# A change to a kernel

A Trainium2 kernel in raw Bass. Each change is traced through the code before it is run; then its result is given, and at the end why.

## The inputs

From the reference program:

~~~python
D_MODEL = 1024
BATCH = 1
SEQ = 512
DEPTH = 2
HEAD_DIM = 64
D_MIX = D_MODEL
N_HEADS_FOX = D_MIX // (2 * HEAD_DIM)
N_HEADS_DIL = D_MIX // (2 * HEAD_DIM)
D_FOX = N_HEADS_FOX * HEAD_DIM
D_DIL = N_HEADS_DIL * HEAD_DIM
N_IN = 4 * D_FOX + N_HEADS_FOX + 4 * D_DIL
PLE_DIM = 256
ROPE_THETA = 500000.0
ROPE_DIM = HEAD_DIM // 4
DILATED_PATTERNS = ((128, 1), (512, 4), (2048, 16))
BLOCK = 128
EPS = 1e-6
NEG = -1e30
FORGET_BIAS_INIT = 3.0
CHUNK = 64
N_MEM = 256
D_MIX_2 = D_MODEL
D_A = D_MIX_2 // 2
D_B = D_MIX_2 - D_A
HGRN_KDIM = 128
HGRN_HEADS = D_A // HGRN_KDIM
HGRN_VDIM = D_A // HGRN_HEADS
POOL_WINDOWS = (2, 4, 8, 16)
POOL_GROUPS = len(POOL_WINDOWS)
POOL_CH = D_B // POOL_GROUPS
D_IN = 4 * D_A + D_B
D_FF = ((8 * D_MODEL // 3) + 127) // 128 * 128
XA_HEADS = 4
XA_HEAD_DIM = D_MODEL // XA_HEADS
_drawn_inputs = setup_inputs
def setup_inputs(seed=0):
    out = dict(first_inputs(seed))
    for name, value in second_inputs(seed + 1).items():
        if name != "x":
            out[name + "_2"] = value
    return out
def setup_inputs(seed=0):
    import zlib
    import numpy as np
    out = dict(_drawn_inputs(seed))
    spreads = {}
    factors = {'b_f': 40.952,
     'qk_norm_g': 3.672,
     'ple_norm_g': 3.472,
     'xa_norm_2': 5.451,
     'mem_norm_2': 3.752}
    for name, (base, spread) in spreads.items():
        noise = np.random.default_rng([zlib.crc32(name.encode()), seed]).standard_normal(out[name].shape)
        drawn = base * np.exp(spread * noise) if base else spread * noise
        out[name] = __import__('jax').numpy.asarray(drawn.astype(out[name].dtype))
    for name, factor in factors.items():
        out[name] = (out[name] * factor).astype(out[name].dtype)
    return out
~~~

## The kernel

This version passes the check below. Parts that the changes do not touch are left out, as marked.

~~~python
from contextlib import ExitStack
import numpy as np
import concourse.bass as bass
from concourse import mybir
F32 = mybir.dt.float32
F32R = mybir.dt.float32r
I32 = mybir.dt.int32
U8 = mybir.dt.uint8
ALU = mybir.AluOpType
ACT = mybir.ActivationFunctionType
AX = mybir.AxisListType
P = 128
DEPTH = 2
SEQ = 512
NT = SEQ // P
# ... lines 16 to 27 left out
MT = NMEM // P
DFF = 2816
DA = 512
HH = 4
LEVELS = 7
# ... lines 33 to 38 left out
NCHUNK = DFF // 256
# ... lines 40 to 44 left out
def constants():
# ... lines 46 to 61 left out
    level = np.zeros((P, LEVELS + 1, P), np.float32)
    masks = []
    for n in range(LEVELS):
# ... lines 65 to 70 left out
    level[:, LEVELS] = s <= t
    after = (s > t).astype(np.float32)
# ... lines 73 to 86 left out
        self.sem, self.base = sem, base
    def at(self, n):
        return self.sem, self.base + n
# ... lines 90 to 130 left out
class Weights:
# ... lines 132 to 177 left out
        at = ("a12", "a11", "a22", "s1", "s3", "s2", "s4").index(name)
# ... lines 179 to 226 left out
    def lo_quarter(self, dve, g, j):
        part = slice(j * 512, (j + 1) * 512)
        if j == 0:
            assert g == self.lo_next, g
            self.lo_next += 1
            dve.wait_ge(*self.hi_done.at(g + 1))
        i = dve.tensor_tensor(self.lo[g % 2][:, part], self.raw[g % 2][:, part], self.hi[g % 2][:, part], ALU.subtract)
        if j == 3:
            i.then_inc(self.lo_done.sem, 1)
# ... lines 236 to 241 left out
def split_products(pe, out, still, moving, first, last, onto=False):
# ... lines 243 to 245 left out
    return pe.matmul(out, sl, mh, start=False, stop=last, skip_group_check=onto)
def tokens_block(pe, w, g, u, half, outs, nt=NT, ready=None, before=None):
    w.ready(pe, g)
    order = [(j, t) for j in range(4) for t in range(nt)] if ready else [(j, t) for t in range(nt) for j in range(4)]
    for j, t in order:
# ... lines 251 to 255 left out
        last = split_products(pe, outs(t), [x[:, k, t * P:(t + 1) * P] for x in u], w.part(g, j * 512, 512), k == 0, k == KD - 1)
    last.then_inc(w.used.sem, 1)
def features_block(pe, w, g, u, outs, ready=None, chunk_done=None, hooks={}):
    w.ready(pe, g)
    for f, k in [(f, k) for k in range(KD) for f in range(2)] if ready else [(f, k) for f in range(2) for k in range(KD)]:
        if ready and f == 0:
            ready(pe, k)
        last = split_products(pe, outs(f), w.part(g, k * 256 + f * P, P), [x[:, k, :] for x in u], k == 0, k == KD - 1)
        if chunk_done and f == 0 and k == KD - 1:
            last.then_inc(chunk_done.sem, 1)
        if (f, k) in hooks:
            hooks[f, k](pe)
    last.then_inc(w.used.sem, 1)
class Feed:
    def __init__(self, sig, k, u=None, gain=None, opening=False):
# ... lines 271 to 301 left out
    def __init__(self, sig, k, feed, bank=7, along=True, row_bank=None, negative=False):
# ... lines 303 to 430 left out
class Residual(Stage):
    def __init__(self, sig, k, g0, u, feed, ready, aside=None, banks=(4, 5, 6, 7)):
        self.k, self.g0, self.u, self.feed, self.u_ready, self.aside, self.banks = k, g0, u, feed, ready, aside, banks
        self.first_done, self.turn, self.begun = sig("res_first", 3), None, 0
# ... lines 435 to 485 left out
    def tensor(self, pe):
        if self.turn:
            self.turn.finish(pe, self)
# ... lines 489 to 495 left out
class TurnByTiles(Stage):
# ... lines 497 to 509 left out
    def tile(self, pe, c):
# ... lines 511 to 513 left out
        if c < NT:
            pe.wait_ge(*self.rec.mixed.at(c + 1))
# ... lines 516 to 518 left out
    def finish(self, pe, out):
        for c in (0, 1, 2):
            self.tile(pe, c)
        out.tile(pe, 0, 7)
        pe.wait_ge(*self.rec.outread.at(HH))
        out.tile(pe, 1, 4)
        out.tile(pe, 0, 0)
        out.tile(pe, 0, 1)
        self.tile(pe, 3)
        out.tile(pe, 0, 2)
        out.tile(pe, 1, 5)
        out.tile(pe, 0, 3)
        for c in (6, 7, 0, 1, 2, 3):
            out.tile(pe, 1, c)
# ... lines 533 to 537 left out
class HeadScores:
    def __init__(self, sig, k, m, mask):
        self.PS, self.m, self.mask = k.PS, m, mask
        self.scored, self.shifted, self.exped, self.turned = (
            sig(f"att_{n}", t) for n, t in (("scored", NH), ("shifted", NH), ("exped", NH * NT), ("turned", NH)))
        self.tops = sig("att_tops", NH)
        self.at = [k.PS[:, 1, 384:512], k.PS[:, 2, 0:256], k.PS[:, 1, 0:384], k.PS[:, 0, 0:512]]
    def products(self, pe, h):
# ... lines 546 to 550 left out
        i.then_inc(self.scored.sem, 1)
    def add_mask(self, dve, h):
        m = self.m
        dve.wait_ge(*self.scored.at(h + 1))
# ... lines 555 to 582 left out
class PairScores:
    def __init__(self, sig, k, m, mask):
        self.PS, self.m, self.mask = k.PS, m, mask
        self.scored, self.shifted, self.exped, self.turned = (
            sig(f"att_{n}", t) for n, t in (("scored", NH), ("shifted", NH), ("exped", NH * NT), ("turned", NH)))
        self.tops = sig("att_tops", NH // 2)
    def at(self, odd, t):
        bank, a = ((2, 384), (0, 0), (2, 0), (0, 0))[t]
        return self.PS[:, bank + odd, a:a + (t + 1) * P]
# ... lines 592 to 601 left out
    def next_products(self, pe, pair):
        self.product(pe, pair, 2)
        self.product(pe, pair, 0).then_inc(self.scored.sem, 1)
    def last_products(self, pe, pair):
        pe.wait_ge(*self.tops.at(pair + 1))
        self.product(pe, pair, 1).then_inc(self.scored.sem, 1)
# ... lines 608 to 612 left out
    def mask_tops(self, dve, pair):
        dve.wait_ge(*self.scored.at(2 * pair + 1))
# ... lines 615 to 621 left out
    def mask_last(self, dve, h):
        dve.wait_ge(*self.scored.at(2 * (h // 2) + 2))
# ... lines 624 to 652 left out
class HeadsProjection(Stage):
    def __init__(self, sig, k, m, g0, u, layer, dilated, scores, opening, rows=None, u_ready=None, mixed=None, rows_free=None):
        self.k, self.m, self.g0, self.u, self.layer, self.dilated = k, m, g0, u, layer, dilated
        self.scores, self.opening, self.rows, self.u_ready, self.mixed, self.rows_free = scores, opening, rows, u_ready, mixed, rows_free
# ... lines 657 to 691 left out
    def scalar(self, act):
        k, m, w, g0 = self.k, self.m, self.k.w, self.g0
# ... lines 694 to 700 left out
        def squares(j):
            act.wait_ge(*self.z_out.at(NT * (j + 1)))
            if self.mixed and j == 0:
                act.wait_ge(*self.mixed[0].at(self.mixed[1]))
# ... lines 705 to 765 left out
        k, m, w, g0 = self.k, self.m, self.k.w, self.g0
# ... lines 767 to 848 left out
    def tensor(self, pe):
        k, m, w, g0, u = self.k, self.m, self.k.w, self.g0, self.u
# ... lines 851 to 857 left out
        def project(part, half, bank, before=None):
# ... lines 859 to 912 left out
        else:
            pe.wait_ge(*self.mixed[0].at(self.mixed[1]))
# ... lines 915 to 939 left out
class Attention(Stage):
    def __init__(self, sig, k, m, scores, proj, dest, first):
        self.k, self.m, self.scores, self.proj, self.dest, self.first, self.follower = k, m, scores, proj, dest, first, None
        self.pt_act, self.pt_dve = sig("att_ptact", NH), sig("att_ptdve", NH)
        self.out_done, self.mixed = sig("att_out", PAIRS), sig("att_mixed", PAIRS)
        self.inverse, self.spread, self.weighed = sig("att_inverse", PAIRS), sig("att_spread", PAIRS), sig("att_weighed", PAIRS)
# ... lines 946 to 980 left out
    def weigh(self, dve, pair):
        dve.wait_ge(*self.spread.at(pair + 1))
        dve.wait_ge(*self.proj.g_out.at(pair + 1))
        g = self.m.G[:, pair, :]
        dve.tensor_tensor(g, self.k.PS[:, self.SPREAD, :], g, ALU.mult).then_inc(self.weighed.sem, 1)
    def outputs(self, pe, pair):
# ... lines 987 to 989 left out
        if pair:
            pe.wait_ge(*self.mixed.at(pair))
# ... lines 992 to 998 left out
    def multiply(self, dve, pair):
        dve.wait_ge(*self.out_done.at(pair + 1))
        dve.drain()
        dve.tensor_tensor(self.m.o[pair % 2][:], self.k.PS[:, 7, :], self.m.G[:, pair, :], ALU.mult).then_inc(self.mixed.sem, 1)
    def hi_of(self, act, pair):
        act.wait_ge(*self.mixed.at(pair + 1))
# ... lines 1005 to 1020 left out
class HeadsAttention(Attention):
# ... lines 1022 to 1037 left out
    def vector(self, dve):
        for pair in range(PAIRS):
# ... lines 1040 to 1050 left out
            self.weigh(dve, pair)
# ... lines 1052 to 1055 left out
    def tensor(self, pe):
        proj = self.proj
        for pair in range(PAIRS):
# ... lines 1059 to 1075 left out
            pe.wait_ge(*(self.weighed.at(pair) if pair else proj.g_scaled.at(NT)))
# ... lines 1077 to 1081 left out
class PairAttention(Attention):
# ... lines 1083 to 1100 left out
    def vector(self, dve):
        scores = self.scores
        for pair in range(PAIRS):
            a, b = 2 * pair, 2 * pair + 1
            more = pair < PAIRS - 1
            if pair:
                self.weigh(dve, pair - 1)
# ... lines 1108 to 1125 left out
        self.weigh(dve, PAIRS - 1)
# ... lines 1127 to 1129 left out
    def next_spread(self, pe, pair):
        pe.wait_ge(*(self.mixed.at(pair) if pair else self.proj.g_scaled.at(NT)))
        self.spread_rows(pe, pair)
    def outputs(self, pe, pair):
        pe.wait_ge(*self.weighed.at(pair + 1))
# ... lines 1135 to 1210 left out
        self.k, self.m, self.g0, self.u, self.feed, self.u_ready, self.rows = k, m, g0, u, feed, u_ready, rows
# ... lines 1212 to 1263 left out
class FeedForward(Stage):
    def __init__(self, sig, k, m, g0, u, u_ready, rows, feed, incoming, T, aside=None):
        self.k, self.m, self.g0, self.u, self.u_ready, self.rows, self.feed, self.aside = k, m, g0, u, u_ready, rows, feed, aside
        self.incoming, self.T = incoming, T
        self.scaled, self.silu, self.weighed, self.gated, self.h_hi, self.h_lo = (
            sig(f"ff_{n}", NCHUNK) for n in ("scaled", "silu", "weighed", "gated", "h_hi", "h_lo"))
# ... lines 1270 to 1383 left out
    def vector(self, dve):
# ... lines 1385 to 1422 left out
        def gate_plain(c):
            w.wait_used(dve, self.gate(c))
            dve.wait_ge(*self.weighed.at(c + 1))
            dve.tensor_tensor(m.h[:], k.PS[:, 2:4, :], m.a[:], ALU.mult).then_inc(self.gated.sem, 1)
        def weigh(c):
            dve.wait_ge(*self.silu.at(c + 1))
            dve.tensor_tensor(m.a[:], m.a[:], R, ALU.mult).then_inc(self.weighed.sem, 1)
# ... lines 1430 to 1450 left out
        weigh(0)
# ... lines 1452 to 1460 left out
        weigh(1)
# ... lines 1462 to 1470 left out
        for c in range(PLAIN, NCHUNK):
# ... lines 1472 to 1486 left out
            weigh(c)
# ... lines 1488 to 1504 left out
        last = NCHUNK - 1
        if feed.u:
            add(last, 0)
            add(last, 1)
            feed.split_lo(dve, 0)
            feed.split_lo(dve, 1)
            add(last, 2)
            feed.split_lo(dve, 2)
            feed.split_lo(dve, 3)
            add(last, 3)
# ... lines 1515 to 1519 left out
        else:
            for pair in range(3):
                add(last, pair)
# ... lines 1523 to 1525 left out
            for c in (KD - 2, KD - 1):
                if c == KD - 2:
                    dve.wait_ge(*self.last_first.at(1))
                else:
                    w.wait_used(dve, self.down(last))
# ... lines 1531 to 1663 left out
class MixerProjection(Stage):
    def __init__(self, sig, k, m, g0, u, layer, u_ready, rows, ins, tables):
        self.k, self.m, self.g0, self.u, self.layer, self.u_ready, self.rows, self.ins, self.tables = (
            k, m, g0, u, layer, u_ready, rows, ins, tables)
# ... lines 1668 to 1684 left out
    def scalar(self, act):
        k, m, w, g0 = self.k, self.m, self.k.w, self.g0
# ... lines 1687 to 1719 left out
        each(m.U, 0, ACT.Copy, k.rt).then_inc(self.uread.sem, 1)
# ... lines 1721 to 1729 left out
        k, m, w, g0 = self.k, self.m, self.k.w, self.g0
# ... lines 1731 to 1767 left out
    def tensor(self, pe):
        k, m, w, g0 = self.k, self.m, self.k.w, self.g0
# ... lines 1770 to 1772 left out
        project(0, 1, 0, before=lambda pe, t: self.rows.sums(pe) if t == 1 else None)
        self.rows.turn(pe)
        project(1, 0, 4, before=lambda pe, t: pe.wait_ge(*self.rows.row_ready.at(1)) if t == 3 else None)
# ... lines 1776 to 1785 left out
        for g in range(4):
            for t in range(NT):
                out = k.PS[:, g, t * P:(t + 1) * P]
                i = pe.matmul(out, m.U[:, t, g * P:(g + 1) * P], m.band(g, 1 if t else 0), start=True, stop=t == 0)
                if t:
                    i = pe.matmul(out, m.U[:, t - 1, g * P:(g + 1) * P], m.band(g, 2), start=False, stop=True)
# ... lines 1792 to 1795 left out
class PoolAndStates(Stage):
# ... lines 1797 to 1800 left out
        self.suffix_exp, self.kp, self.dec = sig("states_suffix_exp", NT), sig("states_kp", NT - 1), sig("states_dec", 1)
        self.dec_exp, self.outer = sig("states_dec_exp", 1), sig("states_outer", 1)
    def scalar(self, act):
        k, m, uh = self.k, self.m, self.u[0]
        act.wait_ge(*self.tables.arrived.at(16))
        k.w.wait_used(act, self.proj.g0 + 9)
        act.activation(uh[:, 6, 0:P], m.after, ACT.Copy).then_inc(self.tables_hi.sem, 1)
        for h in range(HH):
            act.activation(m.Q[:, h, :], k.PS[:, 4 + h, :], ACT.Copy).then_inc(self.proj.qread.sem, 1)
        act.activation(uh[:, 4:6, :].rearrange("p a n -> p (a n)"), m.level, ACT.Copy).then_inc(self.tables_hi.sem, 1)
        for c in range(NT):
            act.wait_ge(*self.suffix.at(c + 1))
            act.activation(m.Kp[:, c, :], k.PS[:, 4 + c, :], ACT.Exp).then_inc(self.suffix_exp.sem, 1)
    def vector(self, dve):
        k, m = self.k, self.m
        dve.wait_ge(*self.proj.lf_hi.at(1))
        k.w.wait_used(dve, self.proj.g0 + 9)
        dve.tensor_tensor(self.u[1][:, 0:NT, :], m.LF[:], m.LFhi[:, :, 0:DA], ALU.subtract).then_inc(self.lf_lo.sem, 1)
        for g in range(4):
            dve.wait_ge(*self.mapped.at(g + 1))
            dve.tensor_tensor(m.mix[:, :, DA + g * P:DA + (g + 1) * P], k.PS[:, g, :].rearrange("p (t n) -> p t n", n=P),
                              m.pscale[:, g * P:(g + 1) * P].unsqueeze(1).to_broadcast([P, NT, P]), ALU.mult)\
               .then_inc(self.mapped_read.sem, 1)
        for c in range(NT - 1):
            dve.wait_ge(*self.suffix_exp.at(c + 1))
            dve.tensor_tensor(m.Kp[:, c, :], m.Kp[:, c, :], m.K[:, c, :], ALU.mult).then_inc(self.kp.sem, 1)
        dve.wait_ge(*self.proj.qread.at(HH))
        dve.tensor_tensor(m.Q[:], m.Q[:], k.R[:].unsqueeze(1).to_broadcast([P, HH, SEQ]), ALU.mult)
        dve.drain()
    def lf_hi_of(self, c):
        return self.m.LFhi[:, c, 0:DA]
    def take_states(self, dve):
        k, m = self.k, self.m
        dve.wait_ge(*self.outer.at(1))
        dve.wait_ge(*self.dec_exp.at(1))
        dve.tensor_copy(m.St[:, 0, :], k.PS[:, 5, :]).then_inc(self.state_read.sem, 1)
        for c in (1, 2):
            dve.drain()
            for h in range(HH):
                cols = slice(h * P, (h + 1) * P)
                d = (c - 1) * HH + h
                i = dve.scalar_tensor_tensor(m.St[:, c, cols], m.St[:, c - 1, cols], m.dec[:, d:d + 1],
                                             k.PS[:, 5 + c, cols], ALU.mult, ALU.add)
            i.then_inc(self.state_read.sem, 1)
    def tensor(self, pe):
        k, m, (uh, ul) = self.k, self.m, self.u
        for g in range(4):
            pe.wait_ge(*self.proj.pool_copied.at(g + 1))
            for t in range(NT):
                i = pe.matmul(k.PS[:, g, t * P:(t + 1) * P], m.pT[:, g, t * P:(t + 1) * P], m.pool_w[:, g * P:(g + 1) * P],
                              start=True, stop=True)
            i.then_inc(self.mapped.sem, 1)
        pe.wait_ge(*self.tables_hi.at(1))
        pe.wait_ge(*self.lf_lo.at(1))
        for c in range(NT):
            pe.wait_ge(*self.proj.qread.at(c + 1))
            pe.matmul(k.PS[:, 4 + c, :], uh[:, 6, 0:P], self.lf_hi_of(c), start=True, stop=False)
            pe.matmul(k.PS[:, 4 + c, :], uh[:, 6, 0:P], ul[:, c, :], start=False, stop=True).then_inc(self.suffix.sem, 1)
    def decays(self, pe):
        k, m = self.k, self.m
        for c in (1, 2):
            for h in range(HH):
                d = (c - 1) * HH + h
                i = pe.matmul(k.PS[:, 4, d:d + 1], m.LF[:, c, h * P:(h + 1) * P], m.level[:, LEVELS * P + P - 1:LEVELS * P + P],
                              start=True, stop=True)
        i.then_inc(self.dec.sem, 1)
    def take_decays(self, act):
        act.wait_ge(*self.dec.at(1))
        act.activation(self.m.dec[:], self.k.PS[:, 4, 0:HH * 2], ACT.Exp).then_inc(self.dec_exp.sem, 1)
    def states(self, pe):
        k, m = self.k, self.m
        pe.wait_ge(*self.suffix_exp.at(4))
        pe.wait_ge(*self.kp.at(3))
        for c in range(NT - 1):
            for h in range(HH):
                cols = slice(h * P, (h + 1) * P)
                i = pe.matmul(k.PS[:, 5 + c, cols], m.Kp[:, c, cols], m.V[:, c, cols], start=True, stop=True)
        i.then_inc(self.outer.sem, 1)
class Recurrence(Stage):
    UNITS = 5
# ... lines 1881 to 1889 stand in the diff
    def right(ap, n, side=1):
        mm = P >> (n + 1)
        return ap.rearrange("p (b two m) -> p b two m", two=2, m=mm)[:, :, side, :]
    def gpsimd(self, pool):
        m, right = self.m, self.right
        pool.wait_ge(*self.states.mapped_read.at(4))
        for i in range(2):
            pool.memset(m.AT[i][:], 0.0).then_inc(self.zeroed.sem, 1)
        for h in range(HH):
            pool.wait_ge(*self.kcopied.at(h + 1))
            pool.wait_ge(*self.exped.at(NT * (h + 1)))
# ... lines 1901 to 1906 stand in the diff
            act.wait_ge(*self.kturned.at(h + 1))
            act.activation(m.Kf[h % 2][:], k.PS[:, 4, :], ACT.Copy).then_inc(self.kcopied.sem, 1)
        def exps(h, tiles):
            for c in tiles:
                act.wait_ge(*self.summed.at(NT * h + c + 1))
                b = 2 * (c % 2)
                act.activation(m.E[(h + 1) % 2][:, :, c * P:(c + 1) * P],
                               k.PS[:, b:b + 2, :].rearrange("p a (l t) -> p (a l) t", t=P), ACT.Exp).then_inc(self.exped.sem, 1)
        act.wait_ge(*self.states.mapped_read.at(4))
        keys(0)
        exps(0, range(NT))
        self.states.take_decays(act)
        keys(1)
        exps(1, range(NT))
        for h in range(HH):
            if h == 0:
                k.w.split_hi(act, self.turn.out.g0 + 1)
            if h + 2 < HH:
                keys(h + 2)
            if h == 2:
                for c in (4, 5, 6):
                    self.turn.hi_of(act, c)
            if h == 3:
                self.turn.hi_of(act, 7)
            act.wait_ge(*self.out.at(h + 1))
            if h + 2 < HH:
                exps(h + 2, (0, 1))
            act.activation(m.mix[:, :, h * P:(h + 1) * P], k.PS[:, 7, :].rearrange("p (c v) -> p c v", v=P), ACT.Square)\
               .then_inc(self.outsq.sem, 1)
            if h + 2 < HH:
                exps(h + 2, (2, 3))
            if h == 2:
                self.root(act, 0)
        for c in (0, 1, 2):
            self.turn.hi_of(act, c)
        self.root(act, 1)
        self.turn.hi_of(act, 3)
    def columns(self, n):
        return slice(0, 3 * NT) if n == 0 else slice(3 * NT, HH * NT)
    def root(self, act, n):
        a = self.m.orstd[:, self.columns(n)]
        act.wait_ge(*self.mean.at(n + 1))
        act.activation(a, a, ACT.Sqrt).then_inc(self.rstd.sem, 1)
    def invert(self, dve, n):
        m, a = self.m, self.columns(n)
        dve.tensor_scalar(m.osum[:, a], m.osum[:, a], 1.0 / P, EPS, ALU.mult, ALU.add)
        dve.drain()
        dve.reciprocal(m.orstd[:, a], m.osum[:, a]).then_inc(self.mean.sem, 1)
    def norm(self, dve, n, heads):
        m, a = self.m, self.columns(n)
        dve.wait_ge(*self.rstd.at(n + 1))
        refine(dve, m.osum[:, a], m.orstd[:, a], m.scratch[:, a])
        dve.drain()
        for h in heads:
            part = m.mix[:, :, h * P:(h + 1) * P]
            rs = m.orstd[:, h * NT:(h + 1) * NT].unsqueeze(2).to_broadcast([P, NT, P])
            dve.tensor_tensor(part, part, rs, ALU.mult).then_inc(self.mixed.sem, 1)
    def vector(self, dve):
        k, m, right = self.k, self.m, self.right
        def weigh(h, levels):
            dve.wait_ge(*self.exped.at(NT * (h + 1)))
            E = m.E[(h + 1) % 2]
            for n in levels:
                e = right(E[:, n, :], n)
# ... lines 1971 to 1978 stand in the diff
            AT = m.AT[h % 2]
            for unit in range(self.UNITS):
                dve.wait_ge(*self.scored.at(self.UNITS * h + unit + 1))
                b = 5 + unit % 2
                for n in (2 * unit, 2 * unit + 1):
                    if n < LEVELS:
                        mm = P >> (n + 1)
                        a = (n % 2) * 256
                        dve.copy_predicated(right(AT[:].rearrange("p c t -> p (c t)"), n),
                                            m.masks[:, n * 256:(n + 1) * 256].rearrange("p (b m) -> p b m", m=mm),
                                            k.PS[:, b, a:a + 256].rearrange("p (b m) -> p b m", m=mm))
                        dve.drain()
                if unit == self.UNITS - 1:
                    dve.copy_predicated(AT[:].rearrange("p c t -> p (c t)"), m.masks[:, LEVELS * 256:], k.PS[:, b, :])
# ... lines 1993 to 2006 stand in the diff
        def finish(h):
            dve.wait_ge(*self.outsq.at(h + 1))
            dve.tensor_reduce(m.osum[:, h * NT:(h + 1) * NT], m.mix[:, :, h * P:(h + 1) * P], AX.X, ALU.add)
            dve.drain()
            dve.tensor_tensor(m.mix[:, :, h * P:(h + 1) * P], k.PS[:, 7, :].rearrange("p (c v) -> p c v", v=P),
                              m.G[:, :, h * P:(h + 1) * P], ALU.mult)
            dve.drain()
            dve.sem_inc(self.outread.sem, 1)
        dve.wait_ge(*self.zeroed.at(2))
        weigh(0, range(LEVELS))
# ... lines 2017 to 2030 stand in the diff
        self.invert(dve, 1)
        for c in (0, 1, 2):
            self.turn.lo_of(dve, c)
        self.norm(dve, 1, (3,))
        self.turn.lo_of(dve, 3)
    def tensor(self, pe):
        k, m, right, (uh, ul) = self.k, self.m, self.right, self.u
        def turn_keys(h):
            if h == 0:
                pe.wait_ge(*self.states.suffix_exp.at(1))
            elif h == 1:
                pe.wait_ge(*self.states.dec_exp.at(1))
            else:
                pe.wait_ge(*self.kcopied.at(h))
            for c in range(NT):
                i = pe.transpose(k.PS[:, 4, c * P:(c + 1) * P], m.K[:, c, h * P:(h + 1) * P], k.ident)
            i.then_inc(self.kturned.sem, 1)
        def sums(h, c):
            if NT * h + c >= 2:
                pe.wait_ge(*self.exped.at(NT * h + c - 1))
            for half in range(2):
                bank = k.PS[:, 2 * (c % 2) + half, :]
                pe.matmul(bank, self.states.lf_hi_of(c)[:, h * P:(h + 1) * P], uh[:, 4 + half, :], start=True, stop=False)
                i = pe.matmul(bank, ul[:, c, h * P:(h + 1) * P], uh[:, 4 + half, :], start=False, stop=True)
            i.then_inc(self.summed.sem, 1)
# ... lines 2056 to 2065 stand in the diff
                if unit < self.UNITS - 1:
                    for n in (2 * unit, 2 * unit + 1):
                        if n < LEVELS:
                            for c in range(NT):
                                tile = W[:, n, c * P:(c + 1) * P]
                                a = (n % 2) * 256 + c * 64
                                for half in range(2 if n else 1):
                                    keys = slice(half * 64, half * 64 + 64)
                                    i = pe.matmul(k.PS[keys, b, a:a + 64], tile[:, keys], right(tile, n), start=True, stop=True)
                else:
                    for c in range(NT):
                        i = pe.matmul(k.PS[:, b, c * P:(c + 1) * P], m.Kf[h % 2][:, c * P:(c + 1) * P],
                                      m.Q[:, h, c * P:(c + 1) * P], start=True, stop=True)
                i.then_inc(self.scored.sem, 1)
                if unit < 2 and 1 <= h < HH - 1:
                    sums(h + 1, 2 + unit)
                if unit == 3 and h < HH - 2:
                    sums(h + 2, 0)
                if unit == 3 and h == 2:
                    pe.wait_ge(*self.exped.at(NT * 3 + 3))
                    self.turn.tile(pe, 4)
                    self.turn.tile(pe, 5)
                if unit in (1, 3) and h == 3:
                    self.turn.out.tile(pe, 0, 4 if unit == 1 else 5)
                if unit == 2 and h == 3:
# ... lines 2091 to 2096 stand in the diff
                pe.wait_ge(*self.states.state_read.at(NT - 1))
            cols = slice(h * P, (h + 1) * P)
            for c in range(NT):
                out = k.PS[:, 7, c * P:(c + 1) * P]
                i = pe.matmul(out, m.AT[h % 2][:, c, :], m.V[:, c, cols], start=True, stop=c == 0)
                if c:
                    i = pe.matmul(out, m.E[(h + 1) % 2][:, LEVELS, c * P:(c + 1) * P], m.St[:, c - 1, cols], start=False, stop=True)
            i.then_inc(self.out.sem, 1)
        turn_keys(0)
        pe.wait_ge(*self.states.mapped_read.at(4))
        pe.wait_ge(*self.states.tables_hi.at(2))
        for c in range(NT):
            sums(0, c)
        pe.wait_ge(*self.kcopied.at(1))
        self.states.decays(pe)
        self.states.states(pe)
        turn_keys(1)
        for c in range(NT):
            sums(1, c)
        for h in range(HH):
            scores(h)
            if h + 2 < HH:
                turn_keys(h + 2)
                sums(h + 2, 1)
            if h == 2:
                pe.wait_ge(*self.exped.at(NT * HH))
                self.turn.tile(pe, 6)
            if h == 3:
                self.turn.out.tile(pe, 0, 6)
            outputs(h)
class CrossProjection(Stage):
    def __init__(self, sig, k, m, g0, u, u_ready, rows, first, gain, mem_in):
        self.k, self.m, self.g0, self.u, self.u_ready, self.rows, self.first, self.gain, self.mem_in = (
            k, m, g0, u, u_ready, rows, first, gain, mem_in)
        self.mem_arrived, self.mem_hi, self.mem_lo = sig("memory_arrived", 16), sig("memory_hi", KD), sig("memory_lo", KD)
        once = 1 if first else 0
        self.mem_squared, self.mem_reduced, self.mem_summed = sig("memory_squared", once), sig("memory_reduced", once), sig("memory_summed", once)
        self.mem_mean, self.mem_root, self.mem_ready = sig("memory_mean", once), sig("memory_root", once), sig("memory_ready", once)
        self.mem_turned, self.mem_row = sig("memory_turned", once), sig("memory_row", once)
        self.q_copied, self.k_copied, self.v_copied = (sig(f"cross_{n}copied", 4) for n in "qkv")
        self.q_lo, self.k_hi, self.k_lo, self.v_lo = (
            sig(n, 4) for n in ("mixer_pooled", "mixer_pool_copied", "states_mapped", "states_mapped_read"))
    def sync(self, sp):
        w = self.k.w
        w.load_upto(sp, self.g0 + 3)
        sp.wait_ge(*w.used.at(self.g0))
        sp.dma_start(self.m.mem_raw[:], self.mem_in).then_inc(self.mem_arrived.sem, 16)
        w.load_upto(sp, self.g0 + 14)
    def scalar(self, act):
        k, m, w, g0 = self.k, self.m, self.k.w, self.g0
        def take_q(b):
            w.wait_used(act, g0 + b)
            j = 2 * (b % 2)
            act.activation(m.q_hi[:, 2 * b:2 * b + 2, :], k.PS[:, j:j + 2, :], ACT.Copy, scale=XD ** -0.5).then_inc(self.q_copied.sem, 1)
        def key_hi(b):
            act.wait_ge(*self.k_copied.at(b + 1))
            act.activation(m.k_hi[:, 2 * b:2 * b + 2, :], m.kT[:, 2 * b:2 * b + 2, :], ACT.Copy).then_inc(self.k_hi.sem, 1)
        w.split_hi(act, g0 + 1)
        self.rows.root(act)
        w.split_hi(act, g0 + 2)
        take_q(0)
        w.split_hi(act, g0 + 3)
        take_q(1)
        act.wait_ge(*self.mem_arrived.at(16))
        if self.first:
            act.activation(m.mem_sq[:], m.mem_raw[:], ACT.Square).then_inc(self.mem_squared.sem, 1)
        for c in range(KD):
            act.activation(m.mem_hi[:, c, :], m.mem_raw[:, c, :], ACT.Copy, scale=self.gain(c)).then_inc(self.mem_hi.sem, 1)
        w.split_hi(act, g0 + 4)
        take_q(2)
        if self.first:
            act.wait_ge(*self.mem_mean.at(1))
            act.activation(k.mem_rt[:], k.mem_rt[:], ACT.Sqrt).then_inc(self.mem_root.sem, 1)
        w.split_hi(act, g0 + 5)
        take_q(3)
        if self.first:
            act.wait_ge(*self.mem_turned.at(1))
            act.activation(k.mem_R[:], k.PS[:, 5, 0:NMEM], ACT.Copy).then_inc(self.mem_row.sem, 1)
        def take_v(n):
            w.wait_used(act, g0 + 9 + 2 * n)
# ... lines 2177 to 2190 left out
        k, m, w, g0 = self.k, self.m, self.k.w, self.g0
# ... lines 2192 to 2254 left out
        k, m, w, g0 = self.k, self.m, self.k.w, self.g0
# ... lines 2256 to 2286 left out
class CrossAttention(Stage):
    BANKS = (4, 4, 0, 2)
    def __init__(self, sig, k, m, u, proj):
        self.k, self.m, self.u, self.proj = k, m, u, proj
        proj.attend = self
        self.scored, self.max, self.exped = sig("att_scored", XH), sig("att_shifted", XH), sig("att_exped", NT * XH)
# ... lines 2293 to 2315 left out
    def maxes(self, dve, h):
        k, m = self.k, self.m
        dve.wait_ge(*self.scored.at(h + 1))
# ... lines 2319 to 2345 left out
    def scores(self, pe, h):
# ... lines 2347 to 2355 left out
        i.then_inc(self.scored.sem, 1)
# ... lines 2357 to 2387 left out
class Closing(Stage):
# ... lines 2389 to 2406 left out
    def tensor(self, pe):
        k, feed = self.k, self.feed
        def add(source, first, last):
            for t in range(NT):
                i = pe.matmul(k.PS[:, self.rows.bank, t:t + 1], source[:, t * P:(t + 1) * P], k.ones[:, 0:1],
                              start=first and t == 0, stop=last and t == NT - 1)
# ... lines 2413 to 2443 left out
    at = mem.top
# ... lines 2445 to 2460 left out
    m.S = [mem.put(f"S{i}", [P, 1280]) for i in range(2)]
# ... lines 2462 to 2473 left out
    m.sig = [mem.put(f"sig{i}", [P, SEQ]) for i in range(2)]
    assert mem.top <= big + 88 * 1024
    return m
def second_memory(mem, k, big, ua, rows_at):
    m = Box()
    ub = big + 16 * 1024
    m.table = mem.put("table2", [P, (LEVELS + 1) * P + P])
    m.level, m.after = m.table[:, 0:(LEVELS + 1) * P], m.table[:, (LEVELS + 1) * P:]
    m.masks = mem.put("masks", [P, (LEVELS + 2) * 256], U8)
    m.osum, m.orstd, m.scratch = (mem.put(n, [P, HH * NT]) for n in ("osum", "orstd", "scratch2"))
    m.dec = mem.put("dec", [P, HH * 2])
# ... lines 2485 to 2506 left out
    m.t1, m.t2, m.U = (mem.put(n, [P, NT, DA]) for n in ("t1", "t2", "U2"))
# ... lines 2508 to 2511 left out
    m.E = [mem.put(f"E{i}", [P, LEVELS + 1, SEQ]) for i in range(2)]
# ... lines 2513 to 2556 left out
    m.Q = mem.put("Q2", [P, HH, SEQ])
# ... lines 2558 to 2562 left out
def two_models(nc, ins, out):
# ... lines 2564 to 2595 left out
    with ExitStack() as ctx:
        sig = Signals(nc, ctx)
        k.w = Weights(sig, raw, hi, lo, ins["weights"])
        k.w.hi2, k.w.lo2, k.w.S = k.w_hi2, k.w_lo2, k.w_S
# ... lines 2600 to 2604 left out
        for layer in range(DEPTH):
# ... lines 2606 to 2611 left out
            free_rows = (scores.scored, NH)
            scores = PairScores(sig, k, m1, m1.mask_dil)
            proj = HeadsProjection(sig, k, m1, g0 + 8, k.UA, layer, True, scores, opening, mixed=(fox.mixed, PAIRS),
# ... lines 2615 to 2617 left out
            mixed = [TwoParts(a, b) for a, b in zip(m1.MT, k.UA)]
            mix_ready = mix_lo_ready(fox, dil)
            ple = PerLayer(sig, k, m1, g0 + 20, layer, ins["pT"], (dil.mixed, PAIRS))
            feed = Feed(sig, k, k.UB, gain1(layer, 1))
            out1 = dil.follower = Residual(sig, k, g0 + 16, mixed, feed, mix_ready, ple, (0, 1, 6, 7))
# ... lines 2623 to 2656 left out
        stages.append(Closing(sig, k, RowNorm(sig, k, feed, bank=1), feed, out))
# ... lines 2658 to 2749 left out
~~~

## The check

Each version is built for the chip and then run in the instruction-level simulator with its race detector on. The run must end, and the outputs must be finite and agree with the reference within bounds. A version can fail by a data race, a semaphore race, a deadlock, NaN or inf, wrong values, a read of memory that it has not written, or a refusal by the build. The simulator fills memory that was never written with NaN and refuses most reads of bytes that still belong to an earlier tile.

## Change 1, to the kernel above

~~~diff
--- before.py
+++ after.py
@@ -1881,9 +1881,9 @@
     def __init__(self, sig, k, m, states, u, tables):
         self.k, self.m, self.states, self.u, self.tables = k, m, states, u, tables
         U = self.UNITS
-        self.mixed, self.keysweighed, self.kturned = sig("rec_mixed", NT), sig("rec_keysweighed", HH * LEVELS), sig("rec_kturned", HH)
+        self.mixed, self.keysweighed, self.kturned = sig("rec_mixed", NT), sig("rec_keysweighed", HH * (LEVELS + 1)), sig("rec_kturned", HH)
         self.kcopied, self.summed, self.exped = sig("rec_kcopied", HH), sig("rec_summed", NT * HH), sig("rec_exped", NT * HH)
-        self.weighed, self.scored, self.kept = sig("rec_weighed", HH * U), sig("rec_scored", U * HH), sig("rec_kept", U * HH)
+        self.weighed, self.scored, self.kept = sig("rec_weighed", HH * (U - 1)), sig("rec_scored", U * HH), sig("rec_kept", U * HH)
         self.out, self.outsq, self.outread = sig("rec_out", HH), sig("rec_outsq", HH), sig("rec_outread", HH)
         self.zeroed, self.mean, self.rstd = sig("rec_zeroed", 2), sig("rec_mean", 2), sig("rec_rstd", 2)
     @staticmethod
@@ -1901,6 +1901,10 @@
             for n in range(LEVELS):
                 e = right(m.E[(h + 1) % 2][:, n, :], n, 0)
                 pool.tensor_tensor(e, e, right(m.Kf[h % 2][:], n, 0), ALU.mult).then_inc(self.keysweighed.sem, 1)
+            if h == 0:
+                pool.wait_ge(*self.weighed.at(1))
+            e = m.E[(h + 1) % 2][:, LEVELS, :]
+            pool.tensor_tensor(e, e, m.Q[:, h, :], ALU.mult).then_inc(self.keysweighed.sem, 1)
     def scalar(self, act):
         k, m = self.k, self.m
         def keys(h):
@@ -1971,8 +1975,6 @@
                 i = dve.tensor_tensor(e, e, right(m.Q[:, h, :], n), ALU.mult)
                 if n % 2 or n == LEVELS - 1:
                     i.then_inc(self.weighed.sem, 1)
-            if LEVELS - 1 in levels:
-                dve.tensor_tensor(E[:, LEVELS, :], E[:, LEVELS, :], m.Q[:, h, :], ALU.mult).then_inc(self.weighed.sem, 1)
         def keep(h):
             if h >= 2:
                 dve.wait_ge(*self.out.at(h - 1))
@@ -1993,14 +1995,11 @@
                 dve.drain()
                 dve.sem_inc(self.kept.sem, 1)
                 last = h == HH - 1
-                if h and unit == 0:
-                    if not last:
-                        finish(h - 1)
-                    weigh(h, (4, 5))
                 if h and unit == 1:
-                    weigh(h, (6,))
-                    if last:
-                        finish(h - 1)
+                    finish(h - 1)
+                if h in (1, 2) and unit == 3:
+                    for j in (2 * h - 2, 2 * h - 1):
+                        k.w.lo_quarter(dve, self.turn.out.g0 + 1, j)
                 if last and unit == 3:
                     self.invert(dve, 0)
                     self.turn.lo_of(dve, 6)
@@ -2017,14 +2016,12 @@
         self.states.take_states(dve)
         for h in range(HH):
             if h:
-                weigh(h, range(4))
-            if h in (1, 2):
-                for j in (2 * h - 2, 2 * h - 1):
-                    k.w.lo_quarter(dve, self.turn.out.g0 + 1, j)
+                weigh(h, range(LEVELS))
             if h == 3:
                 self.turn.lo_of(dve, 4)
                 self.turn.lo_of(dve, 5)
             keep(h)
+        dve.wait_ge(*self.keysweighed.at((LEVELS + 1) * HH))
         self.turn.lo_of(dve, 7)
         self.norm(dve, 0, (0, 1, 2))
         finish(HH - 1)
@@ -2056,10 +2053,11 @@
         def scores(h):
             W = m.E[(h + 1) % 2]
             for unit in range(self.UNITS):
-                pe.wait_ge(*self.weighed.at(self.UNITS * h + unit + 1))
+                if unit < self.UNITS - 1:
+                    pe.wait_ge(*self.weighed.at((self.UNITS - 1) * h + unit + 1))
                 if h == 0 and unit < 2:
                     pe.wait_ge(*self.states.state_read.at(unit + 1))
-                pe.wait_ge(*self.keysweighed.at(LEVELS * h + min(2 * unit + 2, LEVELS)))
+                pe.wait_ge(*self.keysweighed.at((LEVELS + 1) * h + min(2 * unit + 2, LEVELS)))
                 if self.UNITS * h + unit >= 2:
                     pe.wait_ge(*self.kept.at(self.UNITS * h + unit - 1))
                 b = 5 + unit % 2
@@ -2091,6 +2089,7 @@
                     self.turn.tile(pe, 7)
         def outputs(h):
             pe.wait_ge(*self.kept.at(self.UNITS * (h + 1)))
+            pe.wait_ge(*self.keysweighed.at((LEVELS + 1) * (h + 1)))
             if h:
                 pe.wait_ge(*self.outread.at(h))
             else:
~~~

### Trace

1. Hunks in order.
- `__init__`: `keysweighed` grows from 28 to 32 counts, `weighed` shrinks from 20 to 16.
- `gpsimd`: an eighth Pool multiply per head, `E[(h+1)%2][:, LEVELS, :]` times `m.Q[:, h, :]`, with a wait on `weighed.at(1)` at head 0.
- `weigh`: the same multiply leaves DVE with its increment.
- `keep`: the split weighs of levels 4 to 6 go. `finish(h - 1)` runs after unit 1 for every h ≥ 1, and `lo_quarter` runs after unit 3 for h = 1, 2.
- DVE main loop: `weigh(h, range(LEVELS))` comes before `keep(h)`, and a wait for `keysweighed` 32 follows the loop.
- `scores`: new arithmetic for `weighed` and `keysweighed`.
- `outputs`: a new wait on `keysweighed.at(8(h+1))`.

2. Counts. In `weigh`, `if n % 2 or n == LEVELS - 1` fires at n = 1, 3, 5, 6, which is four per head and 16 in all. PE waits for 4h+unit+1 at units 0 to 3. For h = 0 that is 1, 2, 3, 4, matching levels 0-1, 2-3, 4-5 and 6. For h = 3 the last is 16. Pool gives 7 + 1 = 8 per head, so 32. PE waits for 8h + min(2·unit+2, 7): at h = 2 these are 18, 20, 22, 23, 23. The eighth increment of a head is asked for only in `outputs`: 8, 16, 24, 32. Declared totals and increments agree, so a base for a later layer would not be shifted by them.

3. Is the new Pool operand legal? E and Q both come from `mem.put` in SBUF, so the Trainium skill's rule on PSUM (GpSimd cannot reach it) is not touched. Both shapes are [P, 512]. The in-place form matches a plain elementwise product, where core k works on its own 16 partitions, so no read crosses cores between consecutive Pool instructions. The seven preceding Pool products touch levels 0 to 6, not row 7.

4. Is Q final when Pool reads it? ACT copies Q with `qread`. DVE waits for `qread.at(HH)`, runs `dve.tensor_tensor(m.Q[:], m.Q[:], k.R...)` and then `dve.drain()`. The first `weighed` increment comes from `weigh(0, ...)`, later on DVE. Pool's `pool.wait_ge(*self.weighed.at(1))` therefore follows the scaled Q for all four heads. No printed line writes Q again before the recurrence ends, so one wait at h = 0 serves all heads.

5. Is row 7 of E final? `pool.wait_ge(*self.exped.at(NT * (h + 1)))` waits for 4, 8, 12, 16, and each `exps` activation covers all eight rows of its tile columns. That orders ACT's write before Pool's read-modify-write.

6. Does PE read row 7 only after Pool? The only reader is `m.E[(h + 1) % 2][:, LEVELS, ...]` in `outputs`. Units 0 to 3 take n < 7, and unit 4 uses Kf and Q. `outputs(h)` begins with `keysweighed.at(8(h+1))`. At h = 0 that is 8, the LEVELS product. This wait replaces the fifth `weighed` count, so the handover closes.

7. Can ACT overwrite E too soon? E[1] holds heads 0 and 2. `exps(2, (0, 1))` follows `act.wait_ge(*self.out.at(1))`, and `out` rises after outputs(0), which waited for Pool's eighth product of head 0. Head 3 over head 1 works the same with `out.at(2)` and 16. DVE's `weigh(2)` waits for `exped` 12, which lies behind the same `out`. Closed.

8. Can Kf be overwritten under Pool? `keys(h+2)` waits for `kturned.at(h+3)`, raised by `turn_keys(h+2)` after scores(h). Unit 3 of scores(h) waits for 8h+7, past the seven Kf products; PE's own Kf read in unit 4 precedes the transpose. The eighth product does not read Kf.

9. Does the wait at h = 0 make a cycle? Pool waits for `weighed` 1. DVE reaches it after `zeroed` 2, which Pool raised earlier, and `exped` 4, from ACT's `exps(0, ...)`. Those need `sums(0, c)`, issued on PE before any wait on Pool's products. `take_states` comes after `weigh(0)` and needs `outer` and `dec_exp`, both ahead of scores(0) on PE. No cycle.

10. Does the later `finish` stall? In keep(1), after unit 1's `kept` count 7, DVE waits for `outsq.at(1)`. ACT raises it after `out.at(1)` and `exps(2, (0, 1))`. The latter need sums(2,0) from unit 3 of scores(0) and sums(2,1) after scores(0); both precede outputs(0). outputs(0) needs `kept` 5, `keysweighed` 8 and `state_read` 3, all available. PE needs `outread` 1 only in outputs(1), after scores(1). scores(1) unit 3 needs `kept` 7, raised before finish(0); unit 4 needs `kept` 8, after it, and finish(0) does not depend on that unit. For keep(2), finish(1) needs `out` 2, and outputs(1) needs `outread` 1, already given in keep(1). `exps(3, (0, 1))` need sums(3,0) in scores(1) unit 3 and sums(3,1), both before outputs(1). Last head: finish(2) stays at unit 1, and `invert(dve, 0)` at unit 3 finds osum of heads 0 to 2 filled.

11. Does the whole weigh before `keep` stall? `weigh(2, range(4))` already waited for `exped` 12 at the same place. Those exps need sums(2,2) and sums(2,3), issued in scores(1) units 0 and 1, which weigh(1) and keep(0) feed. Head 3 is alike with scores(2). Levels 4 to 6 simply come sooner; scores(h) gets its `weighed` counts before keep(h) waits for `scored`.

12. Bank 7 and mix: outputs(h) for h ≥ 1 waits for `outread.at(h)`, raised after finish(h-1) has read PS bank 7 and drained. The later position keeps that order. Square for head h and finish(h-1) touch different columns of mix.

13. `lo_quarter` order: h = 1 gives j = 0, 1 and h = 2 gives j = 2, 3, still ascending, so `assert g == self.lo_next` is met by the same sequence. `hi_done` comes from ACT's `split_hi` at h = 0, ahead of its wait for `out.at(1)`. `lo_done` rises in keep(2) unit 3. The first printed `turn.out.tile` is in scores(3) unit 1, which already requires keep(2)'s counts for its scores, and no earlier printed wait asks for this group. The raw buffer is read for longer; the load's waits are left out, but `lo_done` still rises only after the last quarter.

14. Could reused memory be written while Pool still reads Q or row 7? The destinations of `lo_of` and `hi_of` are left out. On DVE, `lo_of(4)` and `lo_of(5)` follow `exped` 16, hence `out` 2 and Pool's product 16. `lo_of(6)` follows `scored` 19, issued after outputs(2), hence product 24. `lo_of(7)` follows the new wait for 32. On ACT, `hi_of(0)` follows `out.at(4)`, hence 32. ACT's `hi_of(4..7)` stand earlier; their target is not printed, and nothing printed puts it in Q or row 7. Work after outputs(3) on PE inherits its wait for 32.

15. Forecast. The riskiest new access is Pool's multiply into row 7, and it is closed by `pe.wait_ge(*self.keysweighed.at((LEVELS + 1) * (h + 1)))` in `outputs`, with `weighed.at(1)` covering Q. Counts, deadlock paths and buffer reuse close on the printed lines. What remains is reuse of memory in unprinted lines. A pass is the likely result.

Verdict before the run: it passes the check (chance of passing: 83 in 100).

### Result

The version passed the check. It also gave the right result on a Trainium2 chip.

## Why change 1 passed

A near version failed with a data race:

~~~text
RaceCondition: Single-core race (core 0)
WRITE(ul_a_62) without proper synchronization with prior op READ(Q2_221) which is Pool instruction #133, but this WRITE is only synchronized with Pool instructions through #132.
Prior Instruction I-27031 :  PL TensorTensor out=[dt.float32@E0_172_set+3584:[[4096, 128], [1, 512]]] in=[dt.float32@E0_172_set+3584:[[4096, 128], [1, 512]], dt.float32@Q2_221_set+1536:[[2048, 128], [1, 512]]] op=AluOpType.mult  update:S[rec_keysweighed]++1
[cut]
~~~

From that version to this one:

~~~diff
--- before.py
+++ after.py
@@ -2022,4 +2022,5 @@
                 self.turn.lo_of(dve, 5)
             keep(h)
+        dve.wait_ge(*self.keysweighed.at((LEVELS + 1) * HH))
         self.turn.lo_of(dve, 7)
         self.norm(dve, 0, (0, 1, 2))
~~~

The dangerous place is the read of Q by the multiply moved to Pool, because Q's memory is reused inside the recurrence. The near version's message names it: Pool reads `Q2` at element 1536 = 3·512, with E0 at 3584 = 7·512. That is head 3, row `LEVELS`, the 32nd `keysweighed` product. The conflicting write is to `ul_a_62`. The message is cut before the writer; since the missing wait stands directly ahead of `self.turn.lo_of(dve, 7)`, that call is likely the one.

DVE reaches it after `keep(3)`, whose `scored` waits reach PE's unit 4 of `scores(3)`. PE waited there for 8·3 + 7 = 31 only. So DVE was ordered through the 31st product, matching "#132" against "#133". PE's later wait for 32, in `outputs(3)`, does not hold DVE back before `lo_of(dve, 7)`; DVE meets it only through `outsq` in the later `finish(HH - 1)`.

`dve.wait_ge(*self.keysweighed.at((LEVELS + 1) * HH))` asks for 32 before `lo_of(dve, 7)`, so the last product has finished before its Q bytes are overwritten. In the original kernel DVE did this multiply itself, earlier in its own stream than `lo_of(dve, 7)`. The deciding rule comes from the message and code, and the Trainium skill agrees: engines run independently and are ordered only by semaphores. The version with the wait also gave the right result on a chip; no chip run of the near version is shown.

The trace in hindsight. Step 14 decided it: "`lo_of(7)` follows the new wait for 32" is the line the near version lacked. Step 15 then credits the wrong lines: "closed by `pe.wait_ge(...)` in `outputs`, with `weighed.at(1)` covering Q". Both stood in the near version, which still raced on Q; `weighed.at(1)` covers only that Q is ready to read, and DVE's own wait for 32 protects it from reuse. Steps 13 and 14 rested partly on left-out lines: the loads' waits and where `lo_of` and `hi_of` write. The message shows that `ul_a` overlaps Q; the pass settles those doubts for the simulator's race check. Step 4's "No printed line writes Q again before the recurrence ends" misled: by the message, Q's bytes are written again as `ul_a` while the recurrence still runs, so the one wait at h = 0 serves all heads only for Q being ready, not for its reuse. Step 2's "asked for only in `outputs`" is false, since DVE's new wait after the loop also asks for the 32nd count. The recounted totals, 32 and 16, stand.

To carry over. When an operation moves to another engine, check which engine later overwrites each operand's memory, the unchanged inputs included, and whether that engine is ordered after the moved operation's last increment, by its own wait or by a wait on something that follows it; a wait on the consumer's engine may come too late to order it.
